# A change to a kernel

A Trainium2 kernel in raw Bass. Each change is traced through the code before it is run; then its result is given, and at the end why.

## The inputs

From the reference program:

~~~python
D_MODEL = 1024
BATCH = 1
SEQ = 256
DEPTH = 1
CHUNK = 64
HEAD_DIM = 64
N_RWKV_HEADS = 8
N_FOX_HEADS = 8
D_RWKV = N_RWKV_HEADS * HEAD_DIM
D_FOX = N_FOX_HEADS * HEAD_DIM
D_MIX = D_RWKV + D_FOX
DECAY_LORA = 64
AAA_LORA = 64
GATE_LORA = 128
R_OFF = 0
K_OFF = D_RWKV
V_OFF = 2 * D_RWKV
WD_OFF = 3 * D_RWKV
AD_OFF = WD_OFF + DECAY_LORA
GD_OFF = AD_OFF + AAA_LORA
RWKV_COLS = GD_OFF + GATE_LORA
FOX_COLS = 4 * D_FOX + N_FOX_HEADS
D_IN = RWKV_COLS + FOX_COLS
Q_BLOCK = 128
N_EXPERTS = 32
TOP_K = 4
D_EXPERT = D_MODEL
SWIGLU_ALPHA = 1.702
SWIGLU_LIMIT = 7.0
EXPERT_BLOCK = 256
NORM_EPS = 1e-6
GN_EPS = 64e-5
N_MOD = 6
kernel_name = 'hybrid_rwkv7_fox_moe_adaln_block'
_drawn_inputs = setup_inputs
def setup_inputs(seed: int = 0):
    key = jax.random.key(seed)
    ks = jax.random.split(key, 32)
    f32 = jnp.float32
    L = DEPTH
    nrm = lambda k, shape, s: jax.random.normal(k, shape, f32) * s
    gain = lambda k, shape: 1.0 + 0.05 * jax.random.normal(k, shape, f32)
    return {
        'x': nrm(ks[0], (BATCH, SEQ, D_MODEL), 1.0),
        'c': nrm(ks[1], (BATCH, D_MODEL), 1.0),
        'w_ada': nrm(ks[2], (L, D_MODEL, N_MOD * D_MODEL), D_MODEL ** -0.5),
        'b_ada': nrm(ks[3], (L, N_MOD * D_MODEL), 0.02),
        'norm1_g': gain(ks[4], (L, D_MODEL)),
        'w_in': nrm(ks[5], (L, D_MODEL, D_IN), D_MODEL ** -0.5),
        'mu_shift': jax.random.uniform(ks[6], (L, RWKV_COLS), f32),
        'w0': jax.random.uniform(ks[7], (L, D_RWKV), f32, -6.0, -1.0),
        'w2': nrm(ks[8], (L, DECAY_LORA, D_RWKV), 0.5 * DECAY_LORA ** -0.5),
        'a0': nrm(ks[9], (L, D_RWKV), 0.5),
        'a2': nrm(ks[10], (L, AAA_LORA, D_RWKV), AAA_LORA ** -0.5),
        'g2': nrm(ks[11], (L, GATE_LORA, D_RWKV), GATE_LORA ** -0.5),
        'k_k': 0.85 + nrm(ks[12], (L, D_RWKV), 0.05),
        'k_a': gain(ks[13], (L, D_RWKV)),
        'r_k': nrm(ks[14], (L, N_RWKV_HEADS, HEAD_DIM), 0.1),
        'gn_w': gain(ks[15], (L, D_RWKV)),
        'gn_b': nrm(ks[16], (L, D_RWKV), 0.02),
        'b_f': jax.random.uniform(ks[17], (L, N_FOX_HEADS), f32, 1.0, 5.0),
        'q_norm_g': gain(ks[18], (L, HEAD_DIM)),
        'k_norm_g': gain(ks[19], (L, HEAD_DIM)),
        'o_norm_g': gain(ks[20], (L, HEAD_DIM)),
        'w_out': nrm(ks[21], (L, D_MIX, D_MODEL), D_MIX ** -0.5),
        'norm2_g': gain(ks[22], (L, D_MODEL)),
        'w_router': nrm(ks[23], (L, D_MODEL, N_EXPERTS), D_MODEL ** -0.5),
        'b_router': nrm(ks[24], (L, N_EXPERTS), 0.01),
        'w_gate_up': nrm(ks[25], (L, N_EXPERTS, D_MODEL, 2 * D_EXPERT), D_MODEL ** -0.5),
        'b_gate_up': nrm(ks[26], (L, N_EXPERTS, 2 * D_EXPERT), 0.02),
        'w_down': nrm(ks[27], (L, N_EXPERTS, D_EXPERT, D_MODEL), D_EXPERT ** -0.5),
        'b_down': nrm(ks[28], (L, N_EXPERTS, D_MODEL), 0.02),
        'final_g': gain(ks[29], (D_MODEL,)),
    }
def setup_inputs(seed=0):
    import zlib
    import numpy as np
    out = dict(_drawn_inputs(seed))
    spreads = {}
    factors = {'gn_w': 2.972,
     'gn_b': 4.077,
     'q_norm_g': 4.365,
     'k_norm_g': 4.3,
     'b_router': 3.106,
     'b_gate_up': 6.822,
     'b_down': 8.0}
    for name, (base, spread) in spreads.items():
        noise = np.random.default_rng([zlib.crc32(name.encode()), seed]).standard_normal(out[name].shape)
        drawn = base * np.exp(spread * noise) if base else spread * noise
        out[name] = jnp.asarray(drawn.astype(out[name].dtype))
    for name, factor in factors.items():
        out[name] = (out[name] * factor).astype(out[name].dtype)
    return out
~~~

## The kernel

This version passes the check below. Parts that the changes do not touch are left out, as marked.

~~~python
import concourse.bass as bass
from concourse import mybir
from contextlib import ExitStack
F32 = mybir.dt.float32
F32R = mybir.dt.float32r
I32 = mybir.dt.int32
I8 = mybir.dt.int8
U32 = mybir.dt.uint32
ALU = mybir.AluOpType
ACT = mybir.ActivationFunctionType
AX = mybir.AxisListType
P = 128
D = 1024
KT = D // P
T = 256
TT = T // P
# ... lines 17 to 23 left out
NE = 32
TOPK = 4
CT = 4
CAP = P // CT
NQ = D // CT
# ... lines 29 to 48 left out
ALPHA = 1.702
# ... lines 50 to 57 left out
def build(nc, x, c, w_ada, b_ada, norm1_g, w_in, mu_shift, w0, w2, a0, a2, g2, k_k, k_a, r_k, gn_w,
# ... lines 59 to 61 left out
    with ctx:
        sems = {}
        def S(name):
            if name not in sems:
                sems[name] = ctx.enter_context(nc.semaphore(name))
            return sems[name]
# ... lines 68 to 79 left out
        both = Region((nc.sbuf_base + 63) // 64 * 64)
        raw = both("raw", [P, RING, KT, NC])
        ident = both("ident", [P, P])
        items = both("items", [1, NI + 3], I32)
        n_items = both("n_items", [1, 2], I32)
        last_item = both("last_item", [1, NE], I32)
        first_item = both("first_item", [1, NE + 1], I32)
# ... lines 87 to 92 stand in the diff
        xT = moe("xT", [P, 2, CT, CAP])
        aT = moe("aT", [P, 4, 2, CAP])
        xg = moe("xg", [P, NQ])
        evy = moe("evy", [P, NQ])
        gatehot = moe("gatehot", [P, TT, CT, CAP])
        gated = moe("gated", [P, 4, 2, CAP])
        sig = gated
        gate2q = moe("gate2q", [P, NQ])
        ups = moe("ups", [P, 4, 2, CAP])
# ... lines 102 to 104 left out
        scat = moe("scat", [P, T])
        onehot = moe("onehot", [P, TT, CAP])
        bias_i = moe("bias_i", [P, 4, 4])
        spare = moe("spare", [P, 1])
        dn2 = [place(f"dn2_{u}", [P, 2 * D], F32, base + n * SLOT)[0] for u, n in enumerate((19, 21, 25))]
        def at_slot(n, name, shape, dt=F32, off=0):
            return place(name, shape, dt, base + n * SLOT + off)[0]
# ... lines 112 to 115 left out
        x_sb = at_slot(4, "x_sb", [P, TT, D])
# ... lines 117 to 164 left out
        yinv = at_slot(11, "yinv", [P, T], off=3072)
# ... lines 166 to 172 left out
        ones = tail("ones", [P, P])
# ... lines 174 to 178 left out
        hsum = tail("hsum", [P, CAP])
# ... lines 180 to 185 left out
        csw = tail("csw", [P, KT, CAP + NROWS - 1])
        sumsel = tail("sumsel", [P, NROWS])
        rowv = at_slot(16, "rowv", [NROW, P])
        xsq = at_slot(8, "xsq", [P, TT, D])
        csil = tail("csil", [P, KT])
# ... lines 191 to 203 left out
        ysq = at_slot(22, "ysq", [P, NF, T])
        mix_r = at_slot(23, "mix_r", [P, NF, T])
# ... lines 206 to 212 stand in the diff
        h2T = at_slot(12, "h2T", [P, KT, T])
        bgu = at_slot(14, "bgu", [NE, 2 * D])
        wr = at_slot(0, "wr", [P, KT, NE])
        bdn = at_slot(1, "bdn", [P, D])
        rt = Region(base + 2 * SLOT)
        brt = rt("brt", [P, NE])
# ... lines 219 to 240 left out
        ss2 = rt("ss2", [P, 3])
        shcol = rt("shcol", [P, KT])
        shprod = rt("shprod", [P, KT, NE])
        shw = rt("shw", [P, NE])
        rs2 = rt("rs2", [P, 2])
        assert rt.at <= base + 4 * SLOT
        x1q = at_slot(16, "x1q", [P, D])
        gate2 = at_slot(8, "gate2", [P, D])
# ... lines 249 to 252 left out
        mod_d = nc.dram_tensor("mod_rows", [4 * D], F32, kind="Internal").ap()
        cum_d = nc.dram_tensor("cum_rows", [NH * T], F32, kind="Internal").ap()
        bank = [ctx.enter_context(nc.psum_tensor(f"bank{i}", [P, NC], F32)) for i in range(8)]
# ... lines 256 to 300 left out
        def pairs(b, at=0):
            first = at + b // 2 * 2 * P + b % 2
            return slice(first, first + 2 * P - 1, 2)
        def halves(half):
            return slice(half * HD, half * HD + HD), slice((1 - half) * HD, (1 - half) * HD + HD)
        def tile_of(h):
            return h // 2, slice(HD * (h % 2), HD * (h % 2) + HD)
# ... lines 308 to 311 left out
        def _(sp):
            sp.dma_start(x_sb[:, :, :], x[0].rearrange("(t p) n -> p t n", p=P)).then_inc(S("x_in"), 16)
            for n, (kind, j) in enumerate(stream):
# ... lines 315 to 323 left out
            for cc in range(KT):
# ... lines 325 to 329 left out
            for n, u in enumerate((0, 2)):
                sp.wait_ge(S("half_used"), n + 1)
                load_dn(sp, 0, u, 0)
# ... lines 333 to 339 stand in the diff
                load_gu(sp, 1, u, 1)
            load_dn(sp, 1, 2, 1)
            def next_gu(e, before, p):
                for u in range(KT):
# ... lines 344 to 366 left out
            for n in range(2 * TT):
                t, cols = n // 2, slice(n % 2 * NC, (n % 2 + 1) * NC)
# ... lines 369 to 372 left out
        def _(pool):
            made = [0]
            def step(ins):
                made[0] += 1
                ins.then_inc(S("pool_step"), 1)
                pool.wait_ge(S("pool_step"), made[0])
# ... lines 379 to 385 left out
            g.memset(ones[:, :], 1.0).then_inc(S("consts"), 1)
# ... lines 387 to 400 left out
            g.tensor_tensor(center[:, :], center[:, :], ident[:, :], ALU.add).then_inc(S("consts"), 1)
# ... lines 402 to 410 left out
            for half in range(2):
                rows = slice(half * HD, half * HD + HD)
                step(g.tensor_copy(levd[rows, :, :], lev[rows, 0:len(LEVELS) - 1, rows]))
                step(g.tensor_copy(levdT[rows, :, :], levT[rows, 0:len(LEVELS) - 1, rows]))
            g.iota(slots[:, :], pattern=[[1, CAP]], base=1, channel_multiplier=0,
                   allow_small_or_imprecise_dtypes=True).then_inc(S("consts"), 1)
            g.memset(LR[:, :, :, :], 0.0).then_inc(S("LR_zero"), 1)
            for t in (Td, TdT):
                g.tensor_copy(t[:, :, :], identd[:, :].unsqueeze(1).to_broadcast([P, NU, BLK])).then_inc(S("T_ident"), 1)
# ... lines 420 to 424 left out
            for part in range(4):
                hs = slice(2 * part, 2 * part + 2)
                mask = causal[:, :].unsqueeze(1).to_broadcast([P, 2, P])
                step(g.tensor_tensor(cumm[:, hs, :], cumb[:, hs, 0:P], mask, ALU.add))
                g.tensor_tensor(cumb[:, hs, P:T], cumb[:, hs, P:T], mask, ALU.add).then_inc(S("tiles_ready"), 1)
                pool.wait_ge(S("tiles_ready"), part + 1)
            pool.wait_ge(S("p_mm"), INT)
            g.memset(TF[HD:P, :, 0:HD], 0.0).then_inc(S("tiles_ready"), 1)
            pool.wait_ge(S("tiles_ready"), 5)
            pool.wait_ge(S("y_mm"), 3)
            pool.dma_start(x1[:, :, :], x[0].rearrange("(t p) n -> p t n", p=P)).then_inc(S("late_in"), 16)
            pool.wait_ge(S("s_ev"), NH)
# ... lines 437 to 449 stand in the diff
            pool.dma_start(gate2[:, :], mod_d[3 * D:4 * D].partition_broadcast(P)).then_inc(S("late2_in"), 16)
            pool.dma_start(bgu[:, :], b_gate_up[0]).then_inc(S("late2_in"), 16)
# ... lines 452 to 455 left out
            step(g.iota(least[:, :], pattern=[[CAP, MAXB]], base=0, channel_multiplier=0,
                        allow_small_or_imprecise_dtypes=True))
# ... lines 458 to 474 stand in the diff
                if not isinstance(i, int):
                    pool.wait_ge(S("st_mm"), i)
                for t in range(TT):
                    ins = g.tensor_tensor(gatehot[:, t, :, :], onehot[:, t, :].unsqueeze(1).to_broadcast([P, CT, CAP]),
                                          gates[:, t, bass.ds(e_i, 1)].unsqueeze(2).to_broadcast([P, CT, CAP]),
                                          ALU.mult)
                ins.then_inc(S("gatehot_ready"), 1)
# ... lines 482 to 488 left out
        def _(act_e):
            a = nc.scalar
            nrows = 0
            for name, src in (('c', c[0]), ('norm1_g', norm1_g[0]), ('mu_shift', mu_shift[0]), ('w0', w0[0]),
                              ('a0', a0[0]), ('k_k', k_k[0]), ('k_a', k_a[0]), ('gn_w', gn_w[0]),
                              ('gn_b', gn_b[0]), ('b_ada', b_ada[0, 0:2 * D])):
# ... lines 495 to 515 left out
            act_e.wait_ge(S("ms_ready"), 1)
            a.activation(rs[:, :], ss[:, :], ACT.Sqrt).then_inc(S("rms_ready"), 1)
# ... lines 518 to 520 left out
            a.activation(first4[:, :], bank[4][:, :], ACT.Copy).then_inc(S("quarters_ready"), 1)
            act_e.wait_ge(S("modc_ready"), 1)
            for k in range(4):
                act_e.wait_ge(S("xnT"), k // 2 + 1)
                a.activation(hT[:, k, :], bank[k // 2][:, (k % 2) * T:(k % 2) * T + T], ACT.Identity,
                             bias=modc[:, k:k + 1], scale=modc[:, 8 + k:9 + k]).then_inc(S("hT_ready"), 1)
# ... lines 527 to 549 left out
            def root(t, cols, k):
                act_e.wait_ge(S("hms"), k)
                a.activation(t[:, 0:cols], t[:, 0:cols], ACT.Sqrt).then_inc(S("hrms"), 1)
# ... lines 553 to 566 left out
            a.activation(e_b[:, :, :], dtmp[:, :, :], ACT.Exp, scale=-1.0).then_inc(S("exps"), 1)
# ... lines 568 to 573 left out
            a.activation(logd[:, :, P:T], dtmp[:, :, P:T], ACT.Exp, scale=-1.0).then_inc(S("exps"), 1)
# ... lines 575 to 580 left out
            a.activation(mid4[:, :], bank[4][:, :], ACT.Copy).then_inc(S("quarters_ready"), 1)
            act_e.wait_ge(S("tm_src"), 3)
            act_e.dma_start(brows[:, :], b_ada[0, 2 * D:].rearrange("(r n) -> r n", n=NC)).then_inc(S("brows_in"), 16)
            def take_tm(n):
# ... lines 585 to 588 left out
                a.activation(dst, src, ACT.Copy).then_inc(S("tm_ev"), 1)
# ... lines 590 to 598 left out
            for cc in range(TT):
                act_e.wait_ge(S("mv_mm"), cc + 1)
                dst = MVA[:, :, 0, :] if cc else MV0[:, :].rearrange("p (h v) -> p h v", h=NH)
                a.activation(dst, bank[2 + cc][:, :].rearrange("p (h v) -> p h v", h=NH), ACT.Copy).then_inc(S("mv_ev"), 1)
            take_tile(23)
            root(qkinv, 2 * T, 2)
            def take_x(s):
# ... lines 606 to 609 left out
                a.activation(XT_[rows, s % 2, :], bank[4][rows, :], ACT.Copy).then_inc(S("x_ev"), 1)
# ... lines 611 to 629 left out
            def take_prT(h):
# ... lines 631 to 633 left out
                a.activation(prT[:, h % 2, :], bank[5][:, 0:3 * P], ACT.Copy).then_inc(S("prT_ready"), 1)
# ... lines 635 to 641 left out
            a.activation(last8[:, :], bank[3][:, :], ACT.Copy).then_inc(S("quarters_ready"), 1)
            take_prT(3)
            for n, (dst, b) in enumerate(((TMV0[:, :], 4), (TMA[:, 0:4, :, :].rearrange("p h a v -> p (h a v)"), 6),
                                          (TMA[:, 4:8, :, :].rearrange("p h a v -> p (h a v)"), 7))):
                act_e.wait_ge(S("tx_mm"), n + 1)
                a.activation(dst, bank[b][:, :], ACT.Copy).then_inc(S("tx_ev"), 1)
# ... lines 648 to 650 left out
            a.activation(Z1[:, :, :], bank[4][:, 0:T].rearrange("p (m v) -> p m v", m=NF), ACT.Copy)\
             .then_inc(S("z_ev"), 1)
            for t in range(2):
                act_e.wait_ge(S("y_mm"), 2 + t)
                a.activation(yT[:, 2 * t:2 * t + 2, :], bank[(7, 4)[t]][:, :].rearrange("p (m t) -> p m t", m=2),
                             ACT.Copy).then_inc(S("yT_ready"), 1)
            take_prT(5)
            soften(6)
            for t in range(2):
# ... lines 660 to 670 stand in the diff
            act_e.wait_ge(S("o_mm"), NH)
            for t in range(2):
                a.activation(osq[:, 2 * t:2 * t + 2, :], bank[2 + t][:, :].rearrange("p (m t) -> p m t", m=2),
                             ACT.Square).then_inc(S("osq"), 1)
            root(oinv, T, 4)
# ... lines 676 to 682 stand in the diff
                a.activation(rs2[:, t:t + 1], ss2[:, t:t + 1], ACT.Sqrt).then_inc(S("rms_ready"), 1)
            act_e.wait_ge(S("x1_ready"), 2)
            a.activation(x1q[:, :], x1[:, 0, :], ACT.Square, accum_out=ss2[:, 0:1]).then_inc(S("ss_ready"), 1)
            root2(0)
# ... lines 687 to 705 stand in the diff
                act_e.wait_ge(S("gu_mm"), 8 * i + 8)
                act_e.wait_ge(S("turned"), i + 1)
                a.activation(evg[:, :], bank[0][:, :], ACT.Copy).then_inc(S("gu_ev"), 1)
# ... lines 709 to 718 stand in the diff
                a.activation(scat[:, :], bank[3][:, T:2 * T], ACT.Copy).then_inc(S("scat_ready"), 1)
            def sigmoid(i):
                act_e.wait_ge(S("gate_ready"), i + 1)
                a.activation(sig[:, :, :, :], gated[:, :, :, :], ACT.Silu, scale=ALPHA).then_inc(S("sig_ready"), 1)
            def item(i):
# ... lines 724 to 737 stand in the diff
            with act_e.Fori(0, NE // 2 - 1) as q:
                after = act_e.value_load(first_item[0:1, bass.ds(2 * q, 1)], min_val=0, max_val=NI)
# ... lines 740 to 753 left out
            a.activation(spare[:, :], ident[:, 0:1], ACT.Sqrt)
            act_e.wait_ge(S("scattered"), after + 1)
            def square(n):
                t, cols = n // 2, slice(n % 2 * NC, (n % 2 + 1) * NC)
                a.activation(yq[:, cols], bank[4 + n][:, :], ACT.Square, accum_out=ss3[:, n:n + 1]).then_inc(S("ss_ready"), 1)
            def root3(t):
                act_e.wait_ge(S("ms_ready"), 4 + t)
                a.activation(rs3[:, t:t + 1], ss3[:, 2 * t:2 * t + 1], ACT.Sqrt).then_inc(S("rms_ready"), 1)
# ... lines 762 to 769 left out
        def _(dve):
            v = nc.vector
            made = [0]
            def step(ins):
                made[0] += 1
                ins.then_inc(S("dve_step"), 1)
                dve.wait_ge(S("dve_step"), made[0])
# ... lines 777 to 779 left out
            def stt(out_, in0, s, in1, op0, op1):
                return v.scalar_tensor_tensor(out=out_, in0=in0, scalar=s, in1=in1, op0=op0, op1=op1)
# ... lines 782 to 788 left out
            ts(ss[:, :], ss[:, :], 1.0 / D, NORM_EPS, ALU.mult, ALU.add).then_inc(S("ms_ready"), 1)
            dve.wait_ge(S("rms_ready"), 1)
# ... lines 791 to 799 left out
            v.tensor_copy(hback[:, :].rearrange("p (h c) -> p h c", h=2),
                          sumsel[:, 0:2].unsqueeze(2).to_broadcast([P, 2, HD])).then_inc(S("hback_ready"), 1)
# ... lines 802 to 891 left out
            def take_lr(us):
                for u in us:
                    dve.wait_ge(S("lr_mm"), u + 1)
                    b = bank[4 + u % 4][:, :].rearrange("p (a b t) -> p a (b t)", a=2, b=2)
                    v.copy_predicated(LR[:, u, :, :].rearrange("p (a b) t -> p a (b t)", a=2),
                                      lrmask[:, :, :].rearrange("p b t -> p (b t)").unsqueeze(1)
                                      .to_broadcast([P, 2, 2 * P]), b).then_inc(S("lr_ev"), 1)
# ... lines 899 to 956 left out
            def weigh(h):
# ... lines 958 to 962 left out
                dve.wait_ge(S("tiles_ready"), h // 2 + 1)
# ... lines 964 to 1007 left out
            ts(yinv[:, :], bank[6][:, 0:T], 1.0 / HD, GN_EPS, ALU.mult, ALU.add).then_inc(S("hms"), 1)
# ... lines 1009 to 1029 left out
            dve.wait_ge(S("late_in"), 16 * 7)
            step(stt(scale2[:, :], scale2[:, :], 1.0, n2g[:, :], ALU.add, ALU.mult))
            for t in range(TT):
                tt(h2[:, t, :], x1[:, t, :], scale2[:, :], ALU.mult)
            step(tt(n2g[:, :], gate1[:, :], scale2[:, :], ALU.mult))
            step(tt(shprod[:, :, :], shprod[:, :, :], shcol[:, :].unsqueeze(2).to_broadcast([P, KT, NE]), ALU.mult))
            v.tensor_reduce(shw[:, :], shprod[:, :, :].rearrange("p k e -> p e k"), AX.X, ALU.add).then_inc(S("shw_ready"), 1)
            def add_router_rows(n):
                t, j = n // 2, n % 2
                cols = slice(j * NC, (j + 1) * NC)
                dve.wait_ge(S("wo_mm"), n + 1)
                step(tt(xtmp[:, 0, :], bank[WO_BANK[n]][:, :], n2g[:, cols], ALU.mult))
                tt(h2[:, t, cols], h2[:, t, cols], xtmp[:, 0, :], ALU.add).then_inc(S("h2p_ready"), 1)
                dve.wait_ge(S("h2p_ready"), n + 1)
            def add_mix(n):
                t, j = n // 2, n % 2
# ... lines 1046 to 1056 stand in the diff
            add_router_rows(2)
            dve.wait_ge(S("ss_ready"), TT + 1)
# ... lines 1059 to 1079 stand in the diff
            step(i)
            for t in range(TT):
# ... lines 1082 to 1087 left out
            tt(texp[:, :, :], top8[:, :, 0:TOPK], top8[:, :, 0:1].to_broadcast([P, TT, TOPK]), ALU.subtract)\
                .then_inc(S("tdiff"), 1)
            for t in range(TT):
                i = tt(gk[:, t, :, :], iota_e[:, :].unsqueeze(1).to_broadcast([P, TOPK, NE]),
                       idxf[:, t, 0:TOPK].unsqueeze(2).to_broadcast([P, TOPK, NE]), ALU.is_equal)
# ... lines 1093 to 1097 left out
            step(v.reciprocal(tsum[:, :], tsum[:, :]))
            step(tt(texp[:, :, :], texp[:, :, :], tsum[:, :].unsqueeze(2).to_broadcast([P, TT, TOPK]), ALU.mult))
            for t in range(TT):
                i = tt(gk[:, t, :, :], gk[:, t, :, :],
                       texp[:, t, :].unsqueeze(2).to_broadcast([P, TOPK, NE]), ALU.mult)
# ... lines 1103 to 1107 left out
            step(tt(ge[:, :, :], bank[2][:, 2 * NE:3 * NE].unsqueeze(1).to_broadcast([P, MAXB, NE]),
                    least[:, :].unsqueeze(2).to_broadcast([P, MAXB, NE]), ALU.is_gt))
            step(v.tensor_reduce(nblk[:, :], ge[:, :, :].rearrange("p j e -> p e j"), AX.X, ALU.add))
            step(v.tensor_tensor_scan(binc[:, :], ones[:, 0:NE], nblk[:, :], 0.0, ALU.mult, ALU.add))
            step(tt(bexc[:, :], binc[:, :], nblk[:, :], ALU.subtract))
            step(stt(pos[:, :, :], bexc[:, :].unsqueeze(1).to_broadcast([P, TT, NE]), float(CAP),
                     bank[2][:, 0:TT * NE].rearrange("p (t e) -> p t e", t=TT), ALU.mult, ALU.add))
            step(stt(pos[:, :, :], pos[:, :, :], 1.0, sel[:, :, :], ALU.add, ALU.mult))
# ... lines 1116 to 1123 stand in the diff
            ts(last_item[:, :], binc[0:1, :], -1.0, None, ALU.add).then_inc(S("items_ready"), 1)
            ts(n_items[:, :], binc[0:1, NE - 1:NE].to_broadcast([1, 2]), float(-NE), None, ALU.add).then_inc(S("items_ready"), 1)
            v.memset(first_item[:, 0:1], 0).then_inc(S("items_ready"), 1)
            v.tensor_copy(first_item[:, 1:NE + 1], binc[0:1, :]).then_inc(S("items_ready"), 1)
            dve.wait_ge(S("bias_T"), 1)
            bT = bank[1][:, :].rearrange("p (s e) -> p s e", e=NE)
            for j in range(4):
# ... lines 1131 to 1141 stand in the diff
                    self.i, self.at = i, {}
                def step(self, name, ins):
                    self.at[name] = len(self.at) + 1
                    ins.then_inc(S("item_step"), 1)
                def wait(self, name):
                    dve.wait_ge(S("item_step"), self.i * K + self.at[name])
            def select(i):
                e_i = dve.value_load(items[0:1, bass.ds(i + 1, 1)], min_val=0, max_val=NE - 1)
                for t in range(TT):
                    ins = ts(onehot[:, t, :], slots[:, :], pos[:, t, bass.ds(e_i, 1)], None, ALU.is_equal)
                ins.then_inc(S("onehot_ready"), 1)
            def pick_tokens(i, body):
                body.step("slots", ts(slots[:, :], slots[:, :], float(CAP), None, ALU.add))
# ... lines 1155 to 1162 left out
            turned = bank[2][:, :].rearrange("p (b j c) -> p b j c", b=4, j=4)
            def join(i, body):
                dve.wait_ge(S("turned"), i + 2)
                body.wait("bias")
                body.step("gate", tt(gated[:, :, :, :], turned[:, :, 0:2, :],
                                     bias_i[:, :, 0:2].unsqueeze(3).to_broadcast([P, 4, 2, CAP]), ALU.add))
                body.wait("gate")
                ts(gated[:, :, :, :], gated[:, :, :, :], LIMIT, None, ALU.min).then_inc(S("gate_ready"), 1)
                tt(ups[:, :, :, :], turned[:, :, 2:4, :],
                   bias_i[:, :, 2:4].unsqueeze(3).to_broadcast([P, 4, 2, CAP]), ALU.add).then_inc(S("tr_ev"), 1)
# ... lines 1173 to 1180 left out
            def take_y(i):
                dve.wait_ge(S("dn_mm"), 4 * i + 4)
                dve.wait_ge(S("scattered"), i + 1)
                tt(evy[:, :], bank[1][:, 0:NQ], gate2q[:, :], ALU.mult).then_inc(S("y_ev"), 1)
            def item(i):
                body = Body(i)
                pick_tokens(i, body)
                pick_bias(i, body)
                if not isinstance(i, int):
# ... lines 1190 to 1195 stand in the diff
            with dve.Fori(1, n_it) as i:
                item(i)
# ... lines 1198 to 1200 left out
            def mean(t):
                dve.wait_ge(S("ss_ready"), 2 * TT + 1 + 2 * t + 2)
                step(ts(ss3[:, 2 * t:2 * t + 1], ss3[:, 2 * t:2 * t + 1], 1.0 / D, NORM_EPS, ALU.mult, ALU.add))
# ... lines 1204 to 1210 stand in the diff
                dve.wait_ge(S("ss_ready"), 2 * TT + 2 + n)
                stt(yo[:, t, cols], bank[4 + n][:, :], rs3[:, t:t + 1], fg[:, cols], ALU.mult, ALU.mult)\
# ... lines 1213 to 1222 left out
        def _(pe):
            mm, tr = nc.tensor.matmul, nc.tensor.transpose
            pe.wait_ge(S("consts"), 1)
            pe.wait_ge(S("rows_in"), 16 * NROWDMA)
            tr(bank[5][:, 0:NROW], rowv[:, :], ident[0:NROW, 0:NROW]).then_inc(S("rowsT"), 1)
            def ada_rows(j, row, first, last_, b=4):
                n = where[('ada', j)]
                pe.wait_ge(*loaded(n))
                for half in range(2):
                    for q in range(CT):
                        k = CT * half + q
                        i = mm(bank[b][q * CAP:(q + 1) * CAP, :], csw[:, k, NROWS - 1 - row:NROWS - 1 - row + CAP],
                               raw[:, slot_of(n), k, :], start=first and half == 0, stop=last_ and half == 1)
                i.then_inc(S("ada_used"), 1)
            def turn_x(pair):
                for k in (2 * pair, 2 * pair + 1):
                    for t in range(TT):
                        pe.wait_ge(S("xn_ready"), t + 1)
                        i = tr(bank[k // 2][:, (k % 2) * T + t * P:(k % 2) * T + (t + 1) * P],
# ... lines 1242 to 1496 left out
            pe.wait_ge(S("tiles_ready"), 5)
# ... lines 1498 to 1542 left out
            mm(bank[0][0:NROWS, :], ident[0:NROWS, 0:NROWS], brows[:, :], start=False, stop=True).then_inc(S("mod_mm"), 1)
# ... lines 1544 to 1547 left out
            back_heads(yinv, 0, (6, 0), 14)
# ... lines 1549 to 1567 left out
            back_heads(oinv, 0, (1, 5), 17)
            mix_out(3, 0).then_inc(S("half_used"), 1)
# ... lines 1570 to 1579 stand in the diff
                for k in range(KT):
                    if k % 4 == 0:
                        pe.wait_ge(S("h2T_ready"), 2 * t + k // 4 + 1)
                    i = mm(bank[6][:, t * NE:(t + 1) * NE], h2T[:, k, t * P:(t + 1) * P], wr[:, k, :],
                           start=(k == 0), stop=(k == KT - 1))
                return i
            def open_out(n):
                pe.wait_ge(S("x1_ready"), n + 1)
                i = mm(bank[4 + n][:, :], ident[:, :], x1[:, n // 2, n % 2 * NC:(n % 2 + 1) * NC], start=True, stop=False)
                return i
            for n in range(3):
                mix_out(n, 1).then_inc(S("wo_mm"), 1)
            turn_h2(0, 0)
            turn_h2(0, 1)
# ... lines 1594 to 1612 stand in the diff
            mm(bank[2][:, 2 * NE:3 * NE], ones[:, :], sel[:, 1, :], start=False, stop=True)
            mm(bank[2][:, 0:NE], stri[:, :], sel[:, 0, :], start=True, stop=True)
# ... lines 1615 to 1623 stand in the diff
                           start=True, stop=True)
            i.then_inc(S("gT_mm"), 1)
            def gather(i):
                pe.wait_ge(S("onehot_ready"), i + 1)
                if not isinstance(i, int):
                    pe.wait_ge(S("xT_ready"), i)
                    pe.wait_ge(S("scat_ready"), i)
                for t in range(TT):
                    for j in range(CT):
                        g = mm(bank[3][j * CAP:(j + 1) * CAP, 0:NQ], onehot[:, t, :],
                               h2[:, t, j * NQ:(j + 1) * NQ], start=t == 0, stop=t == TT - 1)
                g.then_inc(S("xg_mm"), 1)
            def turn_tokens(i):
                pe.wait_ge(S("xg_ready"), i + 1)
                for b in range(NQ // P):
                    g = tr(bank[3][:, b * P:(b + 1) * P], xg[:, b * P:(b + 1) * P], ident[:, :])
                g.then_inc(S("xT_mm"), 1)
            def turn_gates(i):
                pe.wait_ge(S("gatehot_ready"), i + 1)
                pe.wait_ge(S("xg_ready"), i + 2)
                for t in range(TT):
                    g = tr(bank[3][:, T + t * P:T + (t + 1) * P],
                           gatehot[:, t, :, :].rearrange("p j c -> p (j c)"), ident[:, :])
                g.then_inc(S("st_mm"), 1)
            def gate_up(i, u, p, q):
                pe.wait_ge(S(f"gu_loaded{u}_{p}"), 16 * (q + 1))
                if u == 0:
                    pe.wait_ge(S("xT_ready"), i + 1)
                    pe.wait_ge(S("gu_ev"), i + 1)
                for j in range(CT):
# ... lines 1654 to 1656 left out
            def down(i, p, q):
                pe.wait_ge(S("aT_ready"), i + 1)
                pe.wait_ge(S("y_ev"), i + 1)
                for u in range(4):
                    pe.wait_ge(dn_in(u, p), 16 * (q + 1) if u < 3 else 16 * (2 * q + p + 1))
                    for k in (2 * u, 2 * u + 1):
                        for j in range(CT):
                            at = (k % 2) * D + j * NQ
                            g = mm(bank[1][j * CAP:(j + 1) * CAP, 0:NQ], aT[:, k % 4, k // 4, :],
                                   dn_slab(u, p)[:, at:at + NQ], start=k == 0, stop=k == KT - 1)
                    g.then_inc(S("dn_mm"), 1)
            def turn(i):
                pe.wait_ge(S("gu_ev"), i + 2)
                pe.wait_ge(S("tr_ev"), i + 1)
                for b in range(4):
                    g = tr(bank[2][:, b * P:(b + 1) * P], evg[:, pairs(b)], ident[:, :])
                g.then_inc(S("turned"), 1)
            def scatter(i):
                pe.wait_ge(S("y_ev"), i + 2)
                pe.wait_ge(S("scat_ready"), i + 2)
# ... lines 1677 to 1680 left out
            def scatter_part(part, last_):
                for j in range(CT):
                    t = (j + part) % TT
                    rows = slice(j * CAP, (j + 1) * CAP)
                    o = bank[4 + 2 * t + j // 2][:, (j % 2) * NQ:(j % 2 + 1) * NQ]
# ... lines 1686 to 1700 stand in the diff
                    rows = slice(q * NE, (q + 1) * NE)
# ... lines 1702 to 1707 stand in the diff
                    e, first = 2 * q + p, after
                    after = pe.value_load(first_item[0:1, bass.ds(e + 1, 1)], min_val=0, max_val=NI)
                    with pe.Fori(first, after) as i:
                        for u in range(KT):
# ... lines 1712 to 1723 left out
def kernel(**inputs):
# ... lines 1725 to 1733 left out
    args.append(nc.dram_tensor("out", (1, T, D), F32, kind="ExternalOutput").ap())
# ... lines 1735 to 1740 left out
~~~

## The check

Each version is built for the chip and then run in the instruction-level simulator with its race detector on. The run must end, and the outputs must be finite and agree with the reference within bounds. A version can fail by a data race, a semaphore race, a deadlock, NaN or inf, wrong values, a read of memory that it has not written, or a refusal by the build. The simulator fills memory that was never written with NaN and refuses most reads of bytes that still belong to an earlier tile.

## Change 1, to the kernel above

~~~diff
--- before.py
+++ after.py
@@ -87,6 +87,7 @@
         pos = both("pos", [P, TT, NE])
         gates = both("gates", [P, TT, NE])
         slots = both("slots", [P, CAP])
+        shT = both("shT", [P, 2, CT])
         base = both.at
         SLOT = 4096
         moe = Region(base + 23 * SLOT)
@@ -206,7 +207,7 @@
         yT = at_slot(21, "yT", [P, NF, T])
         x1 = at_slot(4, "x1", [P, TT, D])
         gate1 = at_slot(6, "gate1", [P, D])
-        shift2 = at_slot(9, "shift2", [P, D])
+        shrow = at_slot(9, "shrow", [KT, P])
         scale2 = at_slot(8, "scale2", [P, D])
         n2g = at_slot(7, "n2g", [P, D])
         h2 = at_slot(10, "h2", [P, TT, D])
@@ -333,7 +334,7 @@
             for j, u in enumerate((1, 3)):
                 sp.wait_ge(*used(NS - 2 + j))
                 load_dn(sp, 0, u, 0)
-            free = {17: (S("wo_mm"), 4), 6: (S("x1_ready"), 4), 8: (S("h2_ready"), TT + 1), 14: (S("bias_T"), 1),
+            free = {17: (S("wo_mm"), 4), 6: (S("x1_ready"), 4), 8: (S("tiles_ready"), 7), 14: (S("bias_T"), 1),
                     12: (S("router_mm"), 1), 4: (S("x1_taken"), 1), 0: (S("init_mm"), 1), 2: (S("items_ready"), 5)}
             for u, n in enumerate(ODD):
                 sp.wait_ge(*free[n])
@@ -437,13 +438,14 @@
             pool.dma_start(n2g[:, :], norm2_g[0].partition_broadcast(P)).then_inc(S("late_in"), 16)
             pool.dma_start(wr[:, :, :], wview(w_router[0])).then_inc(S("late2_in"), 16)
             pool.wait_ge(S("mod_out"), 16)
-            for n, t in enumerate((gate1, scale2, shift2)):
-                row = (0, 2, 1)[n]
+            for n, t in enumerate((gate1, scale2)):
+                row = (0, 2)[n]
                 pool.dma_start(t[:, :], mod_d[row * D:(row + 1) * D].partition_broadcast(P))\
                     .then_inc(S("late_in"), 16)
             for q in range(CT):
                 pool.dma_start(bdn[q * NE:(q + 1) * NE, :], b_down[0]).then_inc(S("late2_in"), 16)
             pool.dma_start(brt[:, :], b_router[0].partition_broadcast(P)).then_inc(S("late2_in"), 16)
+            pool.dma_start(shrow[:, :], mod_d[D:2 * D].rearrange("(r p) -> r p", p=P)).then_inc(S("late_in"), 16)
             pool.dma_start(shcol[:, :], mod_d[D:2 * D].rearrange("(p k) -> p k", p=P)).then_inc(S("late_in"), 16)
             pool.dma_start(shprod[:, :, :], w_router[0].rearrange("(p k) e -> p k e", p=P)).then_inc(S("late_in"), 16)
             pool.wait_ge(S("shw_ready"), 1)
@@ -458,17 +460,6 @@
             g.memset(least[:, 0:1], -1.0).then_inc(S("consts"), 1)
             g.iota(iota_p[:, :], pattern=[[0, 1]], base=-1, channel_multiplier=1,
                    allow_small_or_imprecise_dtypes=True).then_inc(S("consts"), 1)
-            pool.wait_ge(S("late2_in"), 16 * 8)
-            step(g.tensor_tensor(bdn[:, :], bdn[:, :], gate2[:, :], ALU.mult))
-            for j in range(CT):
-                rows = slice(j * CAP, (j + 1) * CAP)
-                ins = g.tensor_scalar(gate2q[rows, :], gate2[rows, j * NQ:(j + 1) * NQ], 1.0 / ALPHA, None, ALU.mult)
-                if j < CT - 1:
-                    step(ins)
-            ins.then_inc(S("tiles_ready"), 1)
-            pool.wait_ge(S("tiles_ready"), 6)
-            pool.wait_ge(S("h2_ready"), 2)
-            g.tensor_tensor(h2[:, 1, :], h2[:, 1, :], shift2[:, :], ALU.add).then_inc(S("h2_ready"), 1)
             def weigh(i):
                 e_i = pool.value_load(items[0:1, bass.ds(i + 1, 1)], min_val=0, max_val=NE - 1)
                 pool.wait_ge(S("onehot_ready"), i + 1)
@@ -660,11 +651,11 @@
                 act_e.wait_ge(S("sums_mm"), 12 + t)
                 src = bank[(7, 4)[t]][:, :].rearrange("p (m t) -> p m t", m=2)
                 a.activation(ysq[:, 2 * t:2 * t + 2, :], src, ACT.Square).then_inc(S("ysq_ready"), 1)
+            root(yinv, T, 3)
             act_e.wait_ge(S("mod_mm"), 1)
             a.activation(mrows[:, :], bank[0][0:NROWS, :], ACT.Copy).then_inc(S("mrows_ready"), 1)
             act_e.wait_ge(S("mrows_ready"), 1)
             act_e.dma_start(mod_d.rearrange("(r n) -> r n", n=NC), mrows[:, :]).then_inc(S("mod_out"), 16)
-            root(yinv, T, 3)
             take_prT(6)
             soften(7)
             take_prT(7)
@@ -676,7 +667,7 @@
             def take_h2(t, n):
                 act_e.wait_ge(S("h2_T"), 2 * t + n + 1)
                 a.activation(h2T[:, 4 * n:4 * n + 4, t * P:(t + 1) * P],
-                             bank[(0, 1, 5, 0)[2 * t + n]][:, :].rearrange("p (k t) -> p k t", k=4), ACT.Copy)\
+                             bank[(0, 1, 0, 1)[2 * t + n]][:, :].rearrange("p (k t) -> p k t", k=4), ACT.Copy)\
                  .then_inc(S("h2T_ready"), 1)
             def root2(t):
                 act_e.wait_ge(S("ms_ready"), 2 + t)
@@ -687,19 +678,28 @@
             act_e.wait_ge(S("ss_ready"), TT + 1)
             take_h2(0, 0)
             take_h2(0, 1)
+            def scale_rows(t):
+                act_e.wait_ge(S("rms_ready"), 3 + 2 * t)
+                act_e.wait_ge(S("h2_T"), 2 * t + 2)
+                act_e.wait_ge(S("h2p_ready"), 2 * t + 2)
+                a.activation(h2[:, t, :], h2[:, t, :], ACT.Copy, scale=rs2[:, t:t + 1]).then_inc(S("h2_ready"), 1)
             act_e.wait_ge(S("x1_ready"), 3)
             a.activation(x1q[:, 0:NC], x1[:, 1, 0:NC], ACT.Square, accum_out=ss2[:, 1:2]).then_inc(S("ss_ready"), 1)
             take_h2(1, 0)
+            scale_rows(0)
             take_h2(1, 1)
             act_e.wait_ge(S("x1_ready"), 4)
             a.activation(x1q[:, NC:D], x1[:, 1, NC:D], ACT.Square, accum_out=ss2[:, 2:3]).then_inc(S("ss_ready"), 1)
-            root2(1)
-            act_e.wait_ge(S("rms_ready"), 4)
-            act_e.wait_ge(S("h2_T"), 4)
-            act_e.wait_ge(S("h2p_ready"), 4)
-            a.activation(h2[:, 1, :], h2[:, 1, :], ACT.Copy, scale=rs2[:, 1:2]).then_inc(S("h2_ready"), 1)
+            act_e.wait_ge(S("ms_ready"), 3)
+            a.activation(rs2[:, 1:2], ss2[:, 1:2], ACT.Sqrt).then_inc(S("rms_ready"), 1)
+            scale_rows(1)
             act_e.wait_ge(S("tdiff"), 1)
             a.activation(texp[:, :, :], texp[:, :, :], ACT.Exp).then_inc(S("texp_ready"), 1)
+            act_e.wait_ge(S("late2_in"), 16 * 8)
+            for j in range(CT):
+                rows = slice(j * CAP, (j + 1) * CAP)
+                i = a.activation(gate2q[rows, :], gate2[rows, j * NQ:(j + 1) * NQ], ACT.Copy, scale=1.0 / ALPHA)
+            i.then_inc(S("tiles_ready"), 1)
             act_e.wait_ge(S("gT_mm"), 1)
             a.activation(gT[:, :], bank[3][:, 0:T], ACT.Copy).then_inc(S("gT_ready"), 1)
             def take_gu(i):
@@ -709,10 +709,6 @@
             def take_xg(i):
                 act_e.wait_ge(S("xg_mm"), i + 1)
                 a.activation(xg[:, :], bank[3][:, 0:NQ], ACT.Copy).then_inc(S("xg_ready"), 1)
-            def take_xT(i):
-                act_e.wait_ge(S("xT_mm"), i + 1)
-                a.activation(xT[:, :, :, :].rearrange("p b q c -> p (b q c)"), bank[3][:, 0:T], ACT.Copy)\
-                 .then_inc(S("xT_ready"), 1)
             def take_scat(i):
                 act_e.wait_ge(S("st_mm"), i + 1)
                 act_e.wait_ge(S("scattered"), i + 1)
@@ -724,14 +720,12 @@
                 take_gu(i)
                 take_xg(i + 1)
                 sigmoid(i)
-                take_xT(i + 1)
                 take_scat(i)
             def last_slab(e, after):
                 act_e.wait_ge(S("dn_mm"), 4 * after)
                 load_dn(act_e, e + 1, 3, 0)
             act_e.wait_ge(S("moe_free"), 1)
             take_xg(0)
-            take_xT(0)
             act_e.wait_ge(S("init_mm"), 1)
             act_e.wait_ge(S("items_ready"), 5)
             a.activation(sig[:, 0, 0, 0:1], ident[:, 0:1], ACT.Silu)
@@ -1046,11 +1040,6 @@
                 cols = slice(j * NC, (j + 1) * NC)
                 step(tt(xtmp[:, 1, :], bank[WO_BANK[n]][:, :], gate1[:, cols], ALU.mult))
                 tt(x1[:, t, cols], x1[:, t, cols], xtmp[:, 1, :], ALU.add).then_inc(S("x1_ready"), 1)
-            def shift_rows(t):
-                dve.wait_ge(S("h2_T"), 2 * t + 2)
-                dve.wait_ge(S("h2p_ready"), 2 * t + 2)
-                stt(h2[:, t, :], h2[:, t, :], rs2[:, t:t + 1], shift2[:, :], ALU.mult, ALU.add)\
-                    .then_inc(S("h2_ready"), 1)
             for n in range(2):
                 add_router_rows(n)
                 add_mix(n)
@@ -1059,21 +1048,25 @@
             ts(ss2[:, 0:1], ss2[:, 0:1], 1.0 / D, NORM_EPS, ALU.mult, ALU.add).then_inc(S("ms_ready"), 1)
             add_mix(2)
             dve.wait_ge(S("rms_ready"), 2)
-            step(v.reciprocal(rs2[:, 0:1], rs2[:, 0:1]))
-            shift_rows(0)
+            v.reciprocal(rs2[:, 0:1], rs2[:, 0:1]).then_inc(S("rms_ready"), 1)
+            dve.wait_ge(S("late2_in"), 16 * 8)
+            tt(bdn[:, :], bdn[:, :], gate2[:, :], ALU.mult).then_inc(S("tiles_ready"), 1)
             add_router_rows(3)
             add_mix(3)
+            dve.wait_ge(S("x1_ready"), 4)
+            v.memset(evy[:, :], 0.0).then_inc(S("turned"), 1)
+            v.memset(scat[:, :], 0.0).then_inc(S("scat_ready"), 1)
             dve.wait_ge(S("ss_ready"), TT + 2)
             step(ts(ss2[:, 1:2], ss2[:, 1:2], 1.0 / D, NORM_EPS, ALU.mult, ALU.add))
-            dve.wait_ge(S("late2_in"), 16 * 8)
             dve.wait_ge(S("consts"), 6)
             dve.wait_ge(S("shw_mm"), 1)
-            step(tt(shw[:, :], bank[1][:, 0:NE], brt[:, :], ALU.add))
+            v.tensor_copy(shT[:, :, :], bank[5][:, NE:NE + KT].rearrange("p (q b) -> p b q", b=2))
+            step(tt(shw[:, :], bank[5][:, 0:NE], brt[:, :], ALU.add))
             dve.wait_ge(S("ss_ready"), TT + 3)
             stt(ss2[:, 1:2], ss2[:, 2:3], 1.0 / D, ss2[:, 1:2], ALU.mult, ALU.add).then_inc(S("ms_ready"), 1)
-            dve.wait_ge(S("rms_ready"), 3)
+            dve.wait_ge(S("rms_ready"), 4)
             v.reciprocal(rs2[:, 1:2], rs2[:, 1:2]).then_inc(S("rms_ready"), 1)
-            dve.wait_ge(S("rms_ready"), 4)
+            dve.wait_ge(S("rms_ready"), 5)
             dve.wait_ge(S("router_mm"), 1)
             for t in range(TT):
                 i = stt(logits[:, t, :], bank[6][:, t * NE:(t + 1) * NE], rs2[:, t:t + 1], shw[:, :], ALU.mult, ALU.add)
@@ -1116,8 +1109,12 @@
             for t in range(TT):
                 i = ts(onehot[:, t, :], slots[:, :], pos[:, t, 0:1], None, ALU.is_equal)
             i.then_inc(S("onehot_ready"), 1)
-            v.memset(evy[:, :], 0.0).then_inc(S("turned"), 1)
-            v.memset(scat[:, :], 0.0).then_inc(S("scat_ready"), 1)
+            def take_xT(i):
+                dve.wait_ge(S("xT_mm"), i + 1)
+                tt(xT[:, :, :, :].rearrange("p b q c -> p (b q) c"),
+                   bank[3][:, 0:T].rearrange("p (b q c) -> p (b q) c", b=2, q=CT),
+                   shT[:, :, :].rearrange("p b q -> p (b q)").unsqueeze(2).to_broadcast([P, 2 * CT, CAP]), ALU.add)\
+                    .then_inc(S("xT_ready"), 1)
             step(ts(icmp[:, :], binc[:, :], iota_p[:, 0:1], None, ALU.is_le))
             step(v.tensor_reduce(isum[:, :], icmp[:, :], AX.X, ALU.add))
             ts(isum[:, :], isum[:, :], float(NE - 1), None, ALU.min).then_inc(S("sel_ready"), 1)
@@ -1131,11 +1128,12 @@
                 i = ts(biasT[:, :, :, j].rearrange("p e b -> p b e"), bT[:, 4 * j:4 * j + 4, :], float(j // 2),
                        None, ALU.add)
             i.then_inc(S("biasT_ready"), 1)
+            take_xT(0)
             dve.wait_ge(S("rank_mm"), 2)
             v.tensor_copy(items[:, :], bank[2][0:1, 3 * P:3 * P + NI + 3]).then_inc(S("items_ready"), 1)
             dve.wait_ge(S("items_ready"), 5)
             dve.wait_ge(S("biasT_ready"), 1)
-            dve.wait_ge(S("tiles_ready"), 6)
+            dve.wait_ge(S("tiles_ready"), 7)
             K = KSTEPS
             class Body:
                 def __init__(self, i):
@@ -1190,6 +1188,7 @@
                     take_y(i - 1)
                 join(i, body)
                 act(i, body)
+                take_xT(i + 1)
                 assert len(body.at) == K
             n_it = dve.value_load(n_items[0:1, 0:1], min_val=0, max_val=NI - NE) + NE
             item(0)
@@ -1204,7 +1203,7 @@
                 stt(ss3[:, 2 * t:2 * t + 1], ss3[:, 2 * t + 1:2 * t + 2], 1.0 / D, ss3[:, 2 * t:2 * t + 1], ALU.mult, ALU.add)\
                     .then_inc(S("ms_ready"), 1)
             def invert(t):
-                dve.wait_ge(S("rms_ready"), 5 + t)
+                dve.wait_ge(S("rms_ready"), 6 + t)
                 step(v.reciprocal(rs3[:, t:t + 1], rs3[:, t:t + 1]))
             def finish(n):
                 t, cols = n // 2, slice(n % 2 * NC, (n % 2 + 1) * NC)
@@ -1570,10 +1569,10 @@
             pe.wait_ge(S("mixf_ready"), 3)
             def turn_h2(t, n):
                 pe.wait_ge(S("h2p_ready"), 2 * t + n + 1)
-                if t and n:
-                    pe.wait_ge(S("h2T_ready"), 1)
+                if t:
+                    pe.wait_ge(S("h2T_ready"), n + 1)
                 for k in range(4):
-                    i = tr(bank[(0, 1, 5, 0)[2 * t + n]][:, k * P:(k + 1) * P],
+                    i = tr(bank[(0, 1, 0, 1)[2 * t + n]][:, k * P:(k + 1) * P],
                            h2[:, t, (4 * n + k) * P:(4 * n + k + 1) * P], ident[:, :])
                 i.then_inc(S("h2_T"), 1)
             def route(t):
@@ -1594,19 +1593,21 @@
             mix_out(3, 1).then_inc(S("wo_mm"), 1)
             turn_h2(1, 0)
             pe.wait_ge(S("shw_ready"), 1)
-            pe.wait_ge(S("h2T_ready"), 2)
-            mm(bank[1][:, 0:NE], ones[:, :], shw[:, :], start=True, stop=True).then_inc(S("shw_mm"), 1)
+            pe.wait_ge(S("late_in"), 16 * 7)
+            tr(bank[5][:, NE:NE + KT], shrow[:, :], ident[0:KT, 0:KT])
+            mm(bank[5][:, 0:NE], ones[:, :], shw[:, :], start=True, stop=True).then_inc(S("shw_mm"), 1)
             route(0)
             turn_h2(1, 1)
-            pe.wait_ge(S("h2T_ready"), 3)
-            open_out(1)
+            open_out(0)
             route(1).then_inc(S("router_mm"), 1)
             pe.wait_ge(S("late2_in"), 16 * 8)
-            pe.wait_ge(S("ms_ready"), 3)
+            pe.wait_ge(S("h2T_ready"), 4)
             for r in range(16):
                 i = tr(bank[1][:, r * NE:(r + 1) * NE], bgu[:, pairs(r % 4, r // 4 * NC)], ident[0:NE, 0:NE])
             i.then_inc(S("bias_T"), 1)
-            open_out(0)
+            pe.wait_ge(S("tdiff"), 1)
+            open_out(1)
+            open_out(2)
             pe.wait_ge(S("sel_ready"), 1)
             pe.wait_ge(S("consts"), 6)
             mm(bank[2][:, 2 * NE:3 * NE], ones[:, :], sel[:, 0, :], start=True, stop=False)
@@ -1615,9 +1616,8 @@
             mm(bank[2][:, NE:2 * NE], ones[:, :], sel[:, 0, :], start=True, stop=False)
             mm(bank[2][:, NE:2 * NE], stri[:, :], sel[:, 1, :], start=False, stop=True)\
                 .then_inc(S("rank_mm"), 1)
+            open_out(3).then_inc(S("x1_taken"), 1)
             pe.wait_ge(S("sel_ready"), 2)
-            open_out(2)
-            open_out(3).then_inc(S("x1_taken"), 1)
             for t in range(TT):
                 for q in range(CT):
                     i = mm(bank[3][q * NE:(q + 1) * NE, t * P:(t + 1) * P], gates[:, t, :], ident[:, :],
@@ -1686,15 +1686,14 @@
                     g = mm(o, scat[rows, t * P:(t + 1) * P], evy[rows, :], start=False, stop=last_)
                 return g
             pe.wait_ge(S("moe_free"), 1)
-            pe.wait_ge(S("h2_ready"), TT + 1)
+            pe.wait_ge(S("h2_ready"), TT)
             pe.wait_ge(S("gT_ready"), 1)
             gather(0)
             pe.wait_ge(S("sel_ready"), 3)
             mm(bank[2][0:1, 3 * P:4 * P], isum[:, 0:1], ident[:, :], start=True, stop=True).then_inc(S("rank_mm"), 1)
             turn_tokens(0)
             pe.wait_ge(S("gT_ready"), 1)
-            pe.wait_ge(S("biasT_ready"), 1)
-            pe.wait_ge(S("tiles_ready"), 6)
+            pe.wait_ge(S("tiles_ready"), 7)
             for t in range(TT):
                 for half in range(NOUT):
                     q = 2 * t + half
@@ -1702,6 +1701,7 @@
                     mm(bank[4 + q][:, :], gT[rows, t * P:(t + 1) * P], bdn[rows, half * NC:(half + 1) * NC],
                        start=False, stop=False).then_inc(S(("gu_ev", "y_ev", "tr_ev", "init_mm")[q]), 1)
             pe.wait_ge(S("items_ready"), 4)
+            pe.wait_ge(S("biasT_ready"), 1)
             with pe.Fori(0, NE // 2) as q:
                 after = pe.value_load(first_item[0:1, bass.ds(2 * q, 1)], min_val=0, max_val=NI)
                 for p in range(2):
~~~

### Trace

1. Hunks in order.
- `shT` [P,2,CT] joins `both`, 32 bytes per partition.
- `shift2` becomes `shrow` [8,128] in slot 9.
- `free[8]` waits `tiles_ready` 7.
- Pool loads `shrow` instead of `shift2`, and loses the `bdn` product, `gate2q` and the h2 shift.
- ACT moves `root(yinv,T,3)` ahead of `mrows`, uses banks (0,1,0,1) for h2T, gains `scale_rows` and `gate2q`, and loses `take_xT`.
- DVE gains the `bdn` product, `shT` and `take_xT`, moves two memsets earlier, and shifts the `rms_ready` counts.
- PE puts shw and the shift transpose in bank 5 and moves the `open_out` calls and several waits.

2. Does the new shift land on the right feature? `gather` puts h2[token, q*256+f] in partition q*32+c. Transpose b gives out[p, b*128+q*32+c], which is feature (2q+b)*128+p. `shrow[r,p]` is shift[128r+p], and bank 5 column NE+r holds it. `"p (q b) -> p b q"` with b=2 gives r=2q+b, so the mapping agrees. Empty slots now carry the shift instead of 0, but their `gatehot` is 0 and the values are finite, so they scatter 0. The router transposes h2 before scaling and takes the shift through `shw`.

3. Bank 5: the transpose writes columns 32..39, then `mm(bank[5][:, 0:NE], ... start=True)` clears the bank's bits. Is the transpose lost? The Trainium skill's PSUM page says that the first-matmul flag clears bits, not data. Nothing accumulates onto those columns before DVE reads them after `shw_mm`. `open_out(1)` overwrites bank 5 only after `tdiff`, which follows both reads. The operands are legal: an [8,128] input, an 8x8 identity and 128 output partitions.

4. `late_in` counts x1, n2g, gate1, scale2, shrow, shcol and shprod: 7, matching the waits of 16*7. PE also waits 16*7 before reading `shrow`. `late2_in` counts wr, four bdn, brt, gate2 and bgu: 8. The last are issued after `shw_ready`, which DVE gives before `add_router_rows`, so the new early DVE wait on 16*8 cannot form a cycle.

5. `tiles_ready`: Pool 1 to 5, DVE `bdn` 6, ACT `gate2q` 7. Can DVE's increment meet a wait for 5? DVE first passed `late_in` 16*7, whose x1 DMA Pool issues after its own wait for 5. Every later wait is for 7 and needs both. `free[8]` covers slots 8 and 9: gate2 has both its reads counted in 7. `shrow` was read before `shw_mm`, which precedes `tdiff`, which precedes `gate2q`.

6. `rms_ready`: 1 early, 2 `root2(0)`, 3 DVE reciprocal, 4 ACT Sqrt, 5 DVE reciprocal, 6 and 7 `root3`. `scale_rows(0)` waits 3, `scale_rows(1)` waits 5, and `invert` waits 6+t. The Sqrt at 4 waits `ms_ready` 3, behind DVE's increment 3. `h2_ready` reaches 2, and PE waits TT=2. Slots 2 and 3 hold rs2, and their reload waits `items_ready` 5. That needs `rank_mm` 2, which PE issues after `h2_ready` 2, so both scalings are done.

7. h2T banks: `turn_h2(1,n)` waits `h2T_ready` n+1, exactly the read of bank n. The bias transposes into bank 1 wait `h2T_ready` 4. `open_out(0)` now writes bank 4 after `h2p_ready` 4 but before `x1_ready` 4. `add_mix(3)` may still be reading `WO_BANK[3]`. That constant is left out. If it were 4 there would be a race; `mix_out(3,0)` is issued only after the o heads are handled, while bank 4 held y earlier. This stays unseen.

8. Early memsets: evy is bytes 3072..4095 of slot 23, under mix_r. `dve.wait_ge(S("x1_ready"), 4)` implies all four `wo_mm`, hence PE's reads of mix_r are over. The place of scat depends on lines 102 to 104, left out. The old Pool `gate2q` write in the moe region came earlier than the new ACT one.

9. `root(yinv,T,3)` ahead of the mrows copy: a cycle needs PE to wait for `mrows_ready` before the sums behind `hms` 3. Those lines are left out. The printed order has `mod_mm` before `back_heads(yinv...)`, whose banks (6,0) need both.

10. Loop progress. First trip: `take_xT(0)` needs `xT_mm` 1, hence `xg_ready` 1, `sel_ready` 3 and `gT_ready`. In trip i, DVE does join(i), act(i), then `take_xT(i+1)`. Could PE place scatter(i) before `turn_tokens(i+1)`? Scatter(i) waits `scat_ready` i+2, which old ACT gave only after `take_xT(i+1)`, so the passing order has the tokens first. The last trip has the same i+1 as the old ACT call.

11. Is xT overwritten while gate_up(i) reads it? join(i) waited `turned` i+2. turn(i) follows `gu_ev` i+2, which follows `gu_mm` 8i+8. The reads are over.

12. Bank 3 in the loop is the sharpest place. Old ACT ran `take_xT(i+1)` and then `take_scat(i)`, so `take_scat` could not read bank 3 before `xT_mm` i+2. Now `take_scat(i)` waits `st_mm` i+1 and `scattered` i+1 only. Can `turn_tokens(i+1)` still be writing bank 3? `sigmoid(i)` comes first and waits `gate_ready`, behind turn(i). If turn(i), or the last part of scatter(i-1) that gives `scattered` i+1, stands after `turn_tokens(i+1)` on PE, the order is kept. If both stand before it, PE's write and ACT's read share a bank with nothing ordering them. That loop body is left out.

13. DVE `take_xT(i+1)` and ACT `take_scat(i)` also both read bank 3, columns 0:256 and 256:512, with no mutual wait. The PSUM page says that reads against reads by two engines can collide on silicon. act(i) needs `sig_ready`, so DVE reads only after further work, while ACT's copy follows the sigmoid directly unless `scattered` is late. No printed semaphore orders them.

14. For i+1, gather waits `xT_ready` and `scat_ready`, so its bank 3 write stays behind both readers of the earlier trip. PE waits `biasT_ready` before the loop, where `down` first writes bank 1. `take_xT` takes one PSUM and one SBUF input, which is legal on DVE. `gate2q` keeps its partitions on ACT.

15. Weighing: every count, mapping and reuse that can be traced closes. The riskiest access is bank 3 between `turn_tokens(i+1)`, `take_scat(i)` and `take_xT(i+1)`. The printed line that may close the PE side is `act_e.wait_ge(S("scattered"), i + 1)`, depending on the unseen PE order. The forecast is a pass with real doubt, and a PSUM bank conflict is the leading alternative.

Verdict before the run: it passes the check (chance of passing: 60 in 100).

### Result

The version failed with a data race.

~~~text
PsumBankConflict: PSUM bank conflict (core 0): Activation READ(bank3) and the earlier DVE READ(bank3) both use PSUM bank 3, partitions 0-31, and nothing orders them: the earlier instruction is DVE instruction #305 and engine Activation is only synchronized with DVE instructions through #301.
Prior Instruction I-2092 : DVE TensorTensor wait:S[xT_mm]>=2 out=[dt.float32@xT_59_set:[[256, 128], [1, 256]]] in=[dt.float32@bank3_set:[[512, 128], [1, 256]], dt.float32@shT_58_set:[[8, 128], [1, 8], [0, 32]]] op=AluOpType.add  update:S[xT_ready]++1
Current Instruction I-1343 : ACT Activation wait:S[scattered]>=R[Activation_tmp_1331] out=[dt.float32@scat_68_set:[[256, 128], [1, 256]]] in=[dt.float32@bank3_set+256:[[512, 128], [1, 256]], 0, 1, 0] func=ActivationFunctionType.Copy  update:S[scat_ready]++1
~~~

## Trying a fix

Step 13 names this fault: DVE #305, `take_xT(1)`, and ACT's `take_scat(0)` both read bank 3, while ACT knows DVE only through #301. `take_scat(i)` must wait `xT_ready` i+2, which restores the former read order and also closes step 12's PE question.

~~~diff
--- before.py
+++ after.py
@@ -712,4 +712,5 @@
             def take_scat(i):
                 act_e.wait_ge(S("st_mm"), i + 1)
+                act_e.wait_ge(S("xT_ready"), i + 2)
                 act_e.wait_ge(S("scattered"), i + 1)
                 a.activation(scat[:, :], bank[3][:, T:2 * T], ACT.Copy).then_inc(S("scat_ready"), 1)
~~~

`take_xT(i+1)` gives count i+2, and the next increment lies behind `gather(i+2)`, which waits for this `take_scat(i)`. No printed wait closes a cycle: `take_xg(i+1)` and `sigmoid(i)` stand before the new wait on ACT, and the former ACT order was the same. The risk is a second fault later in the loop or an unseen PE wait, which weighs less than the closed conflict. Chance of passing: 86 in 100.

The patched version passed the check.

The pass confirms that the wait keeps ACT's bank 3 read behind DVE's in this run, which was not on a chip. The patch cures the fault and keeps `take_xT` on DVE. It gives up any overlap of `take_scat(i)` with `turn_tokens(i+1)` and `take_xT(i+1)`. A DVE wait for `scat_ready` i+2 before `take_xT(i+1)` could order the two reads instead, but not PE's write against ACT's read.

## Why change 1 failed

The PSUM page gives the rule: two engines may not touch one bank and quadrant together, reads against reads and disjoint columns included. Before the change, ACT's strict FIFO kept `take_xT(i + 1)` ahead of `take_scat(i)`. If the two reads overlap, a chip raises `PSUM_COLLISION` and mostly returns wrong data. That overlap was not run on a chip.

The trace in hindsight. Step 13 found the pair and wrote "No printed semaphore orders them", and step 15 still forecast a pass. Step 13 confined the rule to "silicon" and leaned on timing: DVE "reads only after further work". Work elsewhere gives no order. The check fails a version for a data race, and the printed waits of `take_scat` name nothing that DVE increments after `take_xT(i + 1)`. That made failure the likelier forecast, though the PE loop body, through which an indirect order could have run, is left out.

Step 15 then named `scattered` as the line that may close the PE side. PE's order could close the DVE and ACT pair only if PE, before it gave `st_mm` i+1 or `scattered` i+1, had passed a wait that covers `take_xT(i+1)`. The printed waits for `xT_ready` i+2 are those of `gate_up(i+1)` and `gather(i+2)`. Where PE issues them beside those two increments is left out, and the message shows that the pair stayed unordered.

Step 12 asked about PE's `turn_tokens(i+1)` write against ACT's read. Its claim that nothing orders them if turn(i) and the last part of scatter(i-1) both stand earlier is too strong: `take_scat(i)` also waits for `st_mm` i+1, so a `turn_gates(i)` placed after `turn_tokens(i+1)` would order them as well. The message does not report that pair. The patched version excludes it, because `xT_ready` i+2 implies `xT_mm` i+2. Step 7's doubt about bank 4 concerns lines that the patched version keeps, and no conflict was reported there. The counts in steps 4, 5, 6 and 11 hold on recount.

To carry over. When a PSUM evacuation moves to another engine, list every other access to that bank × quadrant, reads and disjoint columns included, that the old engine's queue had ordered, and find what orders each pair now: a semaphore wait, a chain of waits through other engines, an explicit drain within one engine, or, for two reads or disjoint columns, the evacuating engine's own queue. A pair with none of these is a finding, however far apart the work seems in time.
